# A change to a kernel

A Trainium2 kernel in Tile. Each change is traced through the code before it is run; then its result is given, and at the end why.

## The reference

~~~python
import numpy as np
def setup_inputs():
    B, N = 8, 2176
    return {
        "a": np.random.randn(B, N, N).astype(np.float32),
        "b": np.random.randn(B, N, N).astype(np.float32),
    }
def reference(a, b):
    prod = np.matmul(a, b)
    traces = np.diagonal(prod, axis1=1, axis2=2).sum(axis=-1)
    return traces.astype(np.float32)
import numpy as _np_drawn
_drawn = setup_inputs
def setup_inputs():
    _np_drawn.random.seed(228853995)
    return _drawn()
~~~

## The kernel

This version passes the check below.

~~~python
from contextlib import ExitStack
import concourse.bass as bass
import concourse.tile as tile
from concourse import mybir
from concourse._compat import with_exitstack
class Counted:
    def __init__(self, nc, name):
        self.sem, self.count = nc.alloc_semaphore(name), 0
    def by(self, ins, n=1):
        ins.then_inc(self.sem, n)
        self.count += n
        return self.count
@with_exitstack
def kernel_body(
    ctx: ExitStack,
    tc: tile.TileContext,
    a: bass.AP,
    b: bass.AP,
    out: bass.AP,
):
    nc = tc.nc
    P = 128
    BATCH, N, N2 = a.shape
    assert N == N2 and N % P == 0
    NT = N // P
    SIX, FIVE = 6, 5
    TWICE = 2 * SIX
    assert TWICE + FIVE == NT
    LAST = BATCH - 1
    bf16 = mybir.dt.bfloat16
    f32 = mybir.dt.float32
    MUL, ADD = mybir.AluOpType.mult, mybir.AluOpType.add
    SLOTS = 3
    HALF = 8 * P
    const = ctx.enter_context(tc.tile_pool(name="const", bufs=1))
    big = ctx.enter_context(tc.tile_pool(name="big", bufs=1))
    psum = ctx.enter_context(tc.tile_pool(name="psum", bufs=1, space=bass.MemoryType.PSUM))
    at = big.tile([P, NT, N], bf16, tag="at")
    a_six = big.tile([P, TWICE, N], bf16, tag="a_six")
    b_six = big.tile([P, TWICE, N], bf16, tag="b_six")
    five = big.tile([P, FIVE, N], bf16, tag="five")
    identity32 = const.tile([P, P], f32, tag="identity32")
    identity16 = const.tile([P, P], bf16, tag="identity16")
    ones = const.tile([P, 1], f32, tag="ones")
    sums = const.tile([P, 2 * LAST], f32, tag="sums")
    late = const.tile([P, 16], f32, tag="late")
    diagonal = const.tile([P, P], bf16, tag="diagonal")
    result = const.tile([P, BATCH], f32, tag="result")
    slots = [psum.tile([P, 8, P], f32, tag=f"aT{k}", name=f"aT{k}") for k in range(SLOTS)]
    trace_ps = psum.tile([P, P], f32, tag="trace")
    total = psum.tile([1, 2 * LAST + 16], f32, tag="total")
    groups = [(0, SIX), (SIX * P, SIX), (TWICE * P, FIVE)]
    def tiles_of(rows, start, m):
        words = rows.bitcast(f32)
        dst = at[:, :, start:start + P * m].rearrange("q v (p r) -> q v p r", r=m)
        pairs, singles = [], []
        for first, bm in groups:
            v = first // P
            if bm % 2 == 0:
                for t in range(bm // 2):
                    pairs.append((v + 2 * t, first // 2 + t, bm // 2))
            else:
                singles += [(v + r, first + r, bm) for r in range(bm)]
        for v, c0, step in pairs:
            yield (
                [(f32, r, words[:, r, c0:c0 + step * (P - 1) + 1:step]) for r in range(m)],
                dst[:, v:v + 2, :, :],
                lambda ps: ps[:, 0:m, :].bitcast(bf16).rearrange("q r (p s) -> q s p r", s=2),
            )
        each = 16 // m
        for at0 in range(0, len(singles), each):
            some = singles[at0:at0 + each]
            yield (
                [
                    (bf16, n * m + r, rows[:, r, c0:c0 + step * (P - 1) + 1:step])
                    for n, (_, c0, step) in enumerate(some) for r in range(m)
                ],
                dst[:, some[0][0]:some[0][0] + len(some), :, :],
                lambda ps, k=len(some): ps.bitcast(bf16).rearrange("q a b -> q (a b)")[
                    :, 0:k * m * P
                ].rearrange("q (n r p) -> q n p r", r=m, p=P),
            )
    six_tiles = [
        t for g in range(2)
        for t in tiles_of(a_six[:, g * SIX:(g + 1) * SIX, :], g * SIX * P, SIX)
    ]
    five_tiles = list(tiles_of(five, TWICE * P, FIVE))
    tiles = five_tiles + six_tiles
    EACH, HEAD = len(tiles), len(five_tiles)
    SECOND = HEAD + len(six_tiles) // 2
    on_vector = [n for n in range(EACH) if n % 4 == 2]
    on_scalar = [n for n in range(EACH) if n % 4 != 2]
    def flat(t):
        return t.rearrange("p r k -> p (r k)")
    def six(src):
        return src[0:TWICE * P, :].rearrange("(g p r) k -> p g (r k)", g=2, r=SIX)
    def rows_of(src, start, m, r0, r1):
        return src[start:start + P * m, :].rearrange("(p r) k -> p (r k)", r=m)[:, r0 * N:r1 * N]
    by_twos = "p (g r) k -> p g (r k)"
    def last_b(v):
        if v < TWICE:
            return b_six[:, v, :]
        return five[:, v - TWICE, :]
    class Piece:
        def __init__(self, v0, v1, lo=0, hi=N, parts=((0, P),)):
            self.v0, self.v1, self.lo, self.hi, self.parts = v0, v1, lo, hi, parts
            t, base = (b_six, 0) if v0 < TWICE else (five, TWICE)
            start, m = next((s, m) for s, m in groups if s <= v0 * P < s + m * P)
            r0, r1 = v0 - start // P, v1 - start // P
            assert r1 <= m and (v1 - v0 == 1 or (lo, hi) == (0, N))
            self.dst = flat(t[:, v0 - base:v1 - base, :])[:, lo:hi + (v1 - v0 - 1) * N]
            src = b[LAST, start:start + P * m, :].rearrange("(p r) k -> p (r k)", r=m)
            self.src = src[:, r0 * N + lo:(r1 - 1) * N + hi]
    pieces = [
        Piece(0, 3), Piece(3, 6), Piece(6, 9), Piece(9, 12), Piece(12, 14),
        Piece(14, 15), Piece(15, 16),
        Piece(16, 17, 4 * P, N), Piece(16, 17, P, 4 * P), Piece(16, 17, 0, P),
    ]
    shares = [
        (0, 3, 0, N), (3, 6, 0, N), (6, 9, 0, N), (9, 12, 0, N), (12, 13, 0, N), (14, 15, 0, N),
        (15, 16, HALF, N), (16, 17, 4 * P, 8 * P),
    ]
    with tc.tile_critical(no_gpsimd_drain=True) as section:
        def counted(name):
            return Counted(nc, name)
        d_a6, d_a5, d_b6, d_b5 = (counted(f"load_{x}") for x in ("a6", "a5", "b6", "b5"))
        d_half = [counted(f"half{g}") for g in range(2)]
        d_late = [counted(f"late{n}") for n in range(len(pieces))]
        zeros, ready = counted("zeros"), counted("ready")
        moved, made = nc.alloc_semaphore("moved"), nc.alloc_semaphore("made")
        free = [nc.alloc_semaphore(f"free{k}") for k in range(SLOTS)]
        scalar_done, vector_done = counted("scalar_done"), counted("vector_done")
        product, early, added = counted("product"), counted("early"), counted("added")
        parts, summed, resulted = counted("parts"), counted("summed"), counted("resulted")
        stored, idle = counted("stored"), nc.alloc_semaphore("idle")
        act, dve = nc.scalar, nc.vector
        words, middle = flat(b_six[:, 0:2, :].bitcast(f32)), N // 2
        row_in, row_cast = counted("row_in"), counted("row_cast")
        row_in.by(act.dma_start(out=words, in_=rows_of(a[0], TWICE * P, FIVE, 0, 1)), 16)
        act.wait_ge(row_in.sem, 16)
        row_cast.by(act.copy(out=five[:, 0, :middle], in_=words[:, :middle]))
        ready.by(dve.memset(ones, 1.0))
        for t in (identity32, identity16):
            zeros.by(dve.memset(t, 0.0))
        dve.wait_ge(row_in.sem, 16)
        row_cast.by(dve.tensor_copy(out=five[:, 0, middle:], in_=words[:, middle:]))
        gp = nc.gpsimd
        arrivals = []
        def fetch(count, dst, src, opens=0):
            reached = count.by(gp.dma_start(out=dst, in_=src), 16)
            if opens:
                arrivals.append((count.sem, reached, opens))
        for n in range(BATCH):
            if n == 0:
                fetch(d_a5, flat(five[:, 1:FIVE, :]), rows_of(a[0], TWICE * P, FIVE, 1, FIVE), 1)
            else:
                gp.wait_ge(product.sem, 2 * n - 1)
                fetch(d_a5, flat(five), rows_of(a[n], TWICE * P, FIVE, 0, FIVE), 1)
                gp.wait_ge(made, EACH * n)
            if n < LAST:
                fetch(d_a6, a_six.rearrange(by_twos, g=2), six(a[n]), 2)
            else:
                for g in range(2):
                    fetch(
                        d_half[g], flat(a_six[:, g * SIX:(g + 1) * SIX, :]),
                        rows_of(a[n], g * SIX * P, SIX, 0, SIX), 1,
                    )
            if n == 0:
                tc.wait_critical_data_deps()
                gp.wait_ge(zeros.sem, 2)
                for t in (identity32, identity16):
                    ready.by(gp.affine_select(
                        out=t, in_=t, compare_op=mybir.AluOpType.not_equal, fill=1.0, base=0,
                        pattern=[[-1, P]], channel_multiplier=1,
                    ))
            if n < LAST:
                gp.wait_ge(made, EACH * n + HEAD)
                fetch(d_b5, flat(five), rows_of(b[n], TWICE * P, FIVE, 0, FIVE))
                if n:
                    gp.wait_ge(product.sem, 2 * n)
                dst, src = b_six.rearrange(by_twos, g=2), six(b[n])
                fetch(d_b6, dst, src)
                continue
            gp.wait_ge(product.sem, 2 * n)
            for k, piece in enumerate(pieces):
                if piece.v0 == TWICE:
                    gp.wait_ge(made, EACH * n + HEAD)
                for p0, p1 in piece.parts:
                    fetch(d_late[k], piece.dst[p0:p1], piece.src[p0:p1])
        for _ in range(20):
            gp.sem_inc(idle)
        gp.drain()
        sp = nc.sync
        sp.wait_ge(row_cast.sem, 2)
        for sem, reached, opens in arrivals:
            sp.wait_ge(sem, reached)
            sp.sem_inc(moved, opens)
        pe = nc.tensor
        pe.addr_align(bass.FETCH_BLOCK_INSTRUCTIONS, offset=0, max_nops=0)
        pe.wait_ge(ready.sem, 3)
        for k in range(SLOTS):
            pe.sem_inc(free[k])
        with nc.Fori(0, BATCH, engines=(mybir.EngineType.PE,), hint_back_edge=True):
            for n, (moves, _, _) in enumerate(tiles):
                if n in (0, HEAD, SECOND):
                    pe.wait_ge(moved, 1).then_inc(moved, -1)
                ps = slots[n % SLOTS]
                pe.wait_ge(free[n % SLOTS], n // SLOTS + 1)
                for dtype, place, src in moves:
                    if dtype == f32:
                        last = pe.transpose(ps[:, place, :], src, identity32)
                    else:
                        ps16 = ps.bitcast(bf16).rearrange("q a b -> q (a b)")
                        last = pe.transpose(ps16[:, place * P:(place + 1) * P], src, identity16)
                last.then_inc(made, 1)
            for k in range(SLOTS):
                uses = len(range(k, EACH, SLOTS))
                pe.wait_ge(free[k], uses).then_inc(free[k], -uses)
        pe.wait_ge(product.sem, 2 * LAST)
        early.by(pe.matmul(total[:, 0:2 * LAST], ones, sums, start=True, stop=True))
        pe.wait_ge(scalar_done.sem, BATCH)
        pe.wait_ge(vector_done.sem, BATCH)
        work = []
        for k, piece in enumerate(pieces):
            for v in range(piece.v0, piece.v1):
                row = last_b(v)
                for c in range(piece.lo, piece.hi, P):
                    if not any(v0 <= v < v1 and lo <= c < hi for v0, v1, lo, hi in shares):
                        work.append((k, at[:, v, c:c + P], row[:, c:c + P]))
        waited = -1
        for w, (k, x, y) in enumerate(work):
            if k != waited:
                pe.wait_ge(d_late[k].sem, d_late[k].count)
                waited = k
            ins = pe.matmul(trace_ps, x, y, start=w == 0, stop=w == len(work) - 1)
        added.by(ins)
        for n in range(BATCH):
            for t in on_scalar:
                _, dst, view = tiles[t]
                if t == on_scalar[0] and n:
                    act.wait_ge(product.sem, 2 * n)
                act.wait_ge(made, EACH * n + t + 1)
                ins = act.copy(out=dst, in_=view(slots[t % SLOTS]))
                if t != on_scalar[-1]:
                    ins.then_inc(free[t % SLOTS], 1)
                else:
                    scalar_done.by(ins)
        def multiply_reduce(x, y, acc, out=None):
            return dve.tensor_tensor_reduce(
                out=x if out is None else out, in0=x, in1=y, scale=1.0, scalar=0.0,
                op0=MUL, op1=ADD, accum_out=acc,
            )
        for n in range(BATCH):
            for t in on_vector:
                _, dst, view = tiles[t]
                if t == on_vector[0] and n:
                    dve.wait_ge(product.sem, 2 * n)
                dve.wait_ge(made, EACH * n + t + 1)
                ins = dve.tensor_copy(out=dst, in_=view(slots[t % SLOTS]))
                if t != on_vector[-1]:
                    ins.then_inc(free[t % SLOTS], 1)
                else:
                    vector_done.by(ins)
            dve.wait_ge(vector_done.sem, n + 1).then_inc(free[on_vector[-1] % SLOTS], 1)
            if n == LAST:
                continue
            dve.wait_ge(scalar_done.sem, n + 1).then_inc(free[on_scalar[-1] % SLOTS], 1)
            for k, (load, full, t, v0) in enumerate((
                (d_b5, 16 * (n + 1), five, TWICE), (d_b6, 16 * (n + 1), b_six, 0),
            )):
                dve.wait_ge(load.sem, full)
                product.by(multiply_reduce(
                    flat(at[:, v0:v0 + t.shape[1], :]), flat(t), sums[:, 2 * n + k:2 * n + k + 1],
                ))
        dve.wait_ge(early.sem, 1)
        dve.reduce_sum(
            out=result[:1, 0:LAST],
            in_=total[:, 0:2 * LAST].rearrange("o (b n) -> o b n", n=2),
            axis=mybir.AxisListType.X,
        )
        copied = {2: EACH * LAST + SECOND + 8, 4: None}
        for cols, (v0, v1, lo, hi) in enumerate(shares):
            k = next(k for k, p in enumerate(pieces) if p.v0 <= v0 < p.v1 and p.lo <= lo < p.hi)
            assert v1 <= pieces[k].v1 and hi <= pieces[k].hi
            if copied.get(cols):
                dve.wait_ge(made, copied[cols])
            elif cols in copied:
                dve.wait_ge(scalar_done.sem, BATCH)
            dve.wait_ge(d_late[k].sem, d_late[k].count)
            if v1 - v0 > 1:
                x, y = flat(at[:, v0:v1, :]), flat(b_six[:, v0:v1, :])
            else:
                x, y = at[:, v0, lo:hi], last_b(v0)[:, lo:hi]
            parts.by(multiply_reduce(x, y, late[:, cols:cols + 1]))
        cols = len(shares)
        dve.wait_ge(added.sem, 1)
        parts.by(multiply_reduce(identity32, trace_ps, late[:, cols:cols + 1], out=diagonal))
        cols += 1
        pe.wait_ge(parts.sem, cols)
        summed.by(pe.matmul(
            total[:, 2 * LAST:2 * LAST + cols], ones, late[:, :cols], start=True, stop=True,
        ))
        dve.wait_ge(summed.sem, 1)
        resulted.by(dve.reduce_sum(
            out=result[:1, LAST:], in_=total[:, 2 * LAST:2 * LAST + cols],
            axis=mybir.AxisListType.X,
        ))
        act.wait_ge(resulted.sem, 1)
        stored.by(act.dma_start(
            out=out.rearrange("(a b) -> a b", a=1), in_=result[:1, :],
        ), 16)
    landed = gp.to_reg(16)
    awaited = gp.wait_ge(stored.sem, landed).then_inc(stored.sem, 1)
    tc.add_manual_dep(
        awaited.ins, section.name,
        mybir.DependencyInfo(mybir.DependencyClass.NoSync, mybir.DependencyReason.DATA),
    )
_INS = ['a', 'b']
_OUTS = [((8,), 'float32')]
def kernel(**inputs):
    import numpy as _np
    import concourse.bacc as _bacc
    import concourse.tile as _tile
    from concourse import mybir as _mybir
    from concourse.bass_utils import run_bass_kernel_spmd as _run
    nc = _bacc.Bacc("TRN2", target_bir_lowering=False, num_devices=1)
    arrays, args = {}, []
    for name in _INS:
        a = _np.ascontiguousarray(inputs[name])
        if a.dtype.kind in "iu":
            a = a.astype(_np.int64)
        arrays[f"in_{name}_dram"] = a
        args.append(nc.dram_tensor(f"in_{name}_dram", a.shape, _mybir.dt.from_np(a.dtype), kind="ExternalInput").ap())
    for i, (shape, dtype) in enumerate(_OUTS):
        dt = _mybir.dt.from_np(_np.dtype(dtype))
        args.append(nc.dram_tensor(f"out_{i}_dram", shape, dt, kind="ExternalOutput").ap())
    with _tile.TileContext(nc) as tc:
        kernel_body(tc, *args)
    r = _run(nc, [arrays], core_ids=[0])
    got = tuple(r.results[0][f"out_{i}_dram"] for i in range(len(_OUTS)))
    return got[0]
~~~

## The check

Each version is built for the chip and then run in the instruction-level simulator with its race detector on. The run must end, and the outputs must be finite and agree with the reference within bounds. A version can fail by a data race, a semaphore race, a deadlock, NaN or inf, wrong values, a read of memory that it has not written, or a refusal by the build. The simulator fills memory that was never written with NaN and refuses most reads of bytes that still belong to an earlier tile. Tile gives a tile its slot at its first write; tiles of one tag take their slots in the order in which the code first writes them, while other ready work may be reordered; a deadlock over slots is found when the kernel is built.

## Change 1, to the kernel above

~~~diff
--- before.py
+++ after.py
@@ -27,28 +27,31 @@
     TWICE = 2 * SIX
     assert TWICE + FIVE == NT
     LAST = BATCH - 1
+    A_FIVE, A_SIXES = 0, (FIVE * P, FIVE * P + SIX * P)
+    CUT = A_SIXES[1]
     bf16 = mybir.dt.bfloat16
     f32 = mybir.dt.float32
     MUL, ADD = mybir.AluOpType.mult, mybir.AluOpType.add
-    SLOTS = 3
+    SLOTS, PRODUCTS = 3, 3
     HALF = 8 * P
     const = ctx.enter_context(tc.tile_pool(name="const", bufs=1))
     big = ctx.enter_context(tc.tile_pool(name="big", bufs=1))
     psum = ctx.enter_context(tc.tile_pool(name="psum", bufs=1, space=bass.MemoryType.PSUM))
     at = big.tile([P, NT, N], bf16, tag="at")
-    a_six = big.tile([P, TWICE, N], bf16, tag="a_six")
+    a_six = big.tile([P, SIX, N], bf16, tag="a_six")
+    a_five = big.tile([P, FIVE, N], bf16, tag="a_five")
     b_six = big.tile([P, TWICE, N], bf16, tag="b_six")
-    five = big.tile([P, FIVE, N], bf16, tag="five")
+    b_five = big.tile([P, FIVE, N], bf16, tag="b_five")
     identity32 = const.tile([P, P], f32, tag="identity32")
     identity16 = const.tile([P, P], bf16, tag="identity16")
     ones = const.tile([P, 1], f32, tag="ones")
-    sums = const.tile([P, 2 * LAST], f32, tag="sums")
+    sums = const.tile([P, PRODUCTS * LAST], f32, tag="sums")
     late = const.tile([P, 16], f32, tag="late")
     diagonal = const.tile([P, P], bf16, tag="diagonal")
     result = const.tile([P, BATCH], f32, tag="result")
     slots = [psum.tile([P, 8, P], f32, tag=f"aT{k}", name=f"aT{k}") for k in range(SLOTS)]
     trace_ps = psum.tile([P, P], f32, tag="trace")
-    total = psum.tile([1, 2 * LAST + 16], f32, tag="total")
+    total = psum.tile([1, PRODUCTS * LAST + 16], f32, tag="total")
     groups = [(0, SIX), (SIX * P, SIX), (TWICE * P, FIVE)]
     def tiles_of(rows, start, m):
         words = rows.bitcast(f32)
@@ -80,16 +83,14 @@
                     :, 0:k * m * P
                 ].rearrange("q (n r p) -> q n p r", r=m, p=P),
             )
-    six_tiles = [
-        t for g in range(2)
-        for t in tiles_of(a_six[:, g * SIX:(g + 1) * SIX, :], g * SIX * P, SIX)
-    ]
-    five_tiles = list(tiles_of(five, TWICE * P, FIVE))
-    tiles = five_tiles + six_tiles
+    five_tiles = list(tiles_of(a_five, A_FIVE, FIVE))
+    six_tiles = [list(tiles_of(a_six, start, SIX)) for start in A_SIXES]
+    tiles = five_tiles + six_tiles[0] + six_tiles[1]
     EACH, HEAD = len(tiles), len(five_tiles)
-    SECOND = HEAD + len(six_tiles) // 2
-    on_vector = [n for n in range(EACH) if n % 4 == 2]
-    on_scalar = [n for n in range(EACH) if n % 4 != 2]
+    SECOND = HEAD + len(six_tiles[0])
+    assert len(six_tiles[0]) % SLOTS == 0
+    on_vector = [n for n in range(EACH) if n % 4 == 3]
+    on_scalar = [n for n in range(EACH) if n % 4 != 3]
     def flat(t):
         return t.rearrange("p r k -> p (r k)")
     def six(src):
@@ -100,11 +101,11 @@
     def last_b(v):
         if v < TWICE:
             return b_six[:, v, :]
-        return five[:, v - TWICE, :]
+        return b_five[:, v - TWICE, :]
     class Piece:
         def __init__(self, v0, v1, lo=0, hi=N, parts=((0, P),)):
             self.v0, self.v1, self.lo, self.hi, self.parts = v0, v1, lo, hi, parts
-            t, base = (b_six, 0) if v0 < TWICE else (five, TWICE)
+            t, base = (b_six, 0) if v0 < TWICE else (b_five, TWICE)
             start, m = next((s, m) for s, m in groups if s <= v0 * P < s + m * P)
             r0, r1 = v0 - start // P, v1 - start // P
             assert r1 <= m and (v1 - v0 == 1 or (lo, hi) == (0, N))
@@ -112,19 +113,26 @@
             src = b[LAST, start:start + P * m, :].rearrange("(p r) k -> p (r k)", r=m)
             self.src = src[:, r0 * N + lo:(r1 - 1) * N + hi]
     pieces = [
-        Piece(0, 3), Piece(3, 6), Piece(6, 9), Piece(9, 12), Piece(12, 14),
+        Piece(0, 3), Piece(3, 5), Piece(5, 6), Piece(6, 9), Piece(9, 12), Piece(12, 14),
         Piece(14, 15), Piece(15, 16),
         Piece(16, 17, 4 * P, N), Piece(16, 17, P, 4 * P), Piece(16, 17, 0, P),
     ]
+    BEFORE, LEAVE = 2, 8
     shares = [
-        (0, 3, 0, N), (3, 6, 0, N), (6, 9, 0, N), (9, 12, 0, N), (12, 13, 0, N), (14, 15, 0, N),
-        (15, 16, HALF, N), (16, 17, 4 * P, 8 * P),
+        (0, 0, 3, 0, CUT), (1, 3, 5, 0, CUT), (2, 5, 6, 0, CUT), (2, 0, 6, CUT, N),
+        (3, 6, 9, 0, N), (4, 9, 11, 0, N), (6, 14, 15, 0, N), (7, 15, 16, HALF, N),
+        (8, 16, 17, 4 * P, 8 * P),
     ]
+    def on_vector_engine(v, c):
+        return any(v0 <= v < v1 and lo <= c < hi for _, v0, v1, lo, hi in shares)
+    words, middle = flat(b_six[:, 0:2, :].bitcast(f32)), N // 2
+    nc.scalar.dma_start(out=words, in_=rows_of(a[0], A_FIVE, FIVE, 0, 1))
+    nc.scalar.copy(out=a_five[:, 0, :middle], in_=words[:, :middle])
+    nc.vector.tensor_copy(out=a_five[:, 0, middle:], in_=words[:, middle:])
     with tc.tile_critical(no_gpsimd_drain=True) as section:
         def counted(name):
             return Counted(nc, name)
         d_a6, d_a5, d_b6, d_b5 = (counted(f"load_{x}") for x in ("a6", "a5", "b6", "b5"))
-        d_half = [counted(f"half{g}") for g in range(2)]
         d_late = [counted(f"late{n}") for n in range(len(pieces))]
         zeros, ready = counted("zeros"), counted("ready")
         moved, made = nc.alloc_semaphore("moved"), nc.alloc_semaphore("made")
@@ -133,38 +141,39 @@
         product, early, added = counted("product"), counted("early"), counted("added")
         parts, summed, resulted = counted("parts"), counted("summed"), counted("resulted")
         stored, idle = counted("stored"), nc.alloc_semaphore("idle")
-        act, dve = nc.scalar, nc.vector
-        words, middle = flat(b_six[:, 0:2, :].bitcast(f32)), N // 2
-        row_in, row_cast = counted("row_in"), counted("row_cast")
-        row_in.by(act.dma_start(out=words, in_=rows_of(a[0], TWICE * P, FIVE, 0, 1)), 16)
-        act.wait_ge(row_in.sem, 16)
-        row_cast.by(act.copy(out=five[:, 0, :middle], in_=words[:, :middle]))
-        ready.by(dve.memset(ones, 1.0))
-        for t in (identity32, identity16):
-            zeros.by(dve.memset(t, 0.0))
-        dve.wait_ge(row_in.sem, 16)
-        row_cast.by(dve.tensor_copy(out=five[:, 0, middle:], in_=words[:, middle:]))
+        class Stay:
+            def __init__(self, which):
+                self.which, self.eng = which, nc.engines[which]
+                self.regs = nc.alloc_registers(f"stay_{which.name}", engines=(which,))
+                nc.regs_mov(self.regs, 0)
+                self.head = f"stay_{which.name}_head"
+                self.eng.br(self.head)
+                nc.switch_bb(self.head)
+            def mark(self):
+                self.at = self.eng.mark_branch_hint_location()
+            def end(self):
+                after = f"stay_{self.which.name}_after"
+                self.eng.br_lt(self.regs, 0, on_true=self.head, on_false=after).branch_hint(self.at)
+                nc.switch_bb(after)
         gp = nc.gpsimd
+        gp_stays = Stay(mybir.EngineType.Pool)
+        gp_stays.mark()
         arrivals = []
-        def fetch(count, dst, src, opens=0):
+        def fetch(count, dst, src, opens=False):
             reached = count.by(gp.dma_start(out=dst, in_=src), 16)
             if opens:
-                arrivals.append((count.sem, reached, opens))
+                arrivals.append((count.sem, reached))
+        def fetch_six(n, g):
+            fetch(d_a6, flat(a_six), rows_of(a[n], A_SIXES[g], SIX, 0, SIX), True)
+        def fetch_pieces(some):
+            for k in some:
+                fetch(d_late[k], pieces[k].dst, pieces[k].src)
         for n in range(BATCH):
-            if n == 0:
-                fetch(d_a5, flat(five[:, 1:FIVE, :]), rows_of(a[0], TWICE * P, FIVE, 1, FIVE), 1)
-            else:
-                gp.wait_ge(product.sem, 2 * n - 1)
-                fetch(d_a5, flat(five), rows_of(a[n], TWICE * P, FIVE, 0, FIVE), 1)
+            r0 = 0 if n else 1
+            fetch(d_a5, flat(a_five[:, r0:, :]), rows_of(a[n], A_FIVE, FIVE, r0, FIVE), True)
+            if n:
                 gp.wait_ge(made, EACH * n)
-            if n < LAST:
-                fetch(d_a6, a_six.rearrange(by_twos, g=2), six(a[n]), 2)
-            else:
-                for g in range(2):
-                    fetch(
-                        d_half[g], flat(a_six[:, g * SIX:(g + 1) * SIX, :]),
-                        rows_of(a[n], g * SIX * P, SIX, 0, SIX), 1,
-                    )
+            fetch_six(n, 0)
             if n == 0:
                 tc.wait_critical_data_deps()
                 gp.wait_ge(zeros.sem, 2)
@@ -173,51 +182,72 @@
                         out=t, in_=t, compare_op=mybir.AluOpType.not_equal, fill=1.0, base=0,
                         pattern=[[-1, P]], channel_multiplier=1,
                     ))
+            else:
+                gp.wait_ge(product.sem, PRODUCTS * n - 1)
             if n < LAST:
-                gp.wait_ge(made, EACH * n + HEAD)
-                fetch(d_b5, flat(five), rows_of(b[n], TWICE * P, FIVE, 0, FIVE))
-                if n:
-                    gp.wait_ge(product.sem, 2 * n)
-                dst, src = b_six.rearrange(by_twos, g=2), six(b[n])
-                fetch(d_b6, dst, src)
-                continue
-            gp.wait_ge(product.sem, 2 * n)
-            for k, piece in enumerate(pieces):
-                if piece.v0 == TWICE:
-                    gp.wait_ge(made, EACH * n + HEAD)
-                for p0, p1 in piece.parts:
-                    fetch(d_late[k], piece.dst[p0:p1], piece.src[p0:p1])
+                fetch(d_b6, b_six.rearrange(by_twos, g=2), six(b[n]))
+            else:
+                fetch_pieces(range(BEFORE))
+            gp.wait_ge(made, EACH * n + SECOND)
+            fetch_six(n, 1)
+            if n:
+                gp.wait_ge(product.sem, PRODUCTS * n)
+            if n < LAST:
+                fetch(d_b5, flat(b_five), rows_of(b[n], TWICE * P, FIVE, 0, FIVE))
+            else:
+                fetch_pieces(range(BEFORE, len(pieces)))
         for _ in range(20):
             gp.sem_inc(idle)
         gp.drain()
         sp = nc.sync
-        sp.wait_ge(row_cast.sem, 2)
-        for sem, reached, opens in arrivals:
+        for sem, reached in arrivals:
             sp.wait_ge(sem, reached)
-            sp.sem_inc(moved, opens)
+            sp.sem_inc(moved, 1)
         pe = nc.tensor
-        pe.addr_align(bass.FETCH_BLOCK_INSTRUCTIONS, offset=0, max_nops=0)
+        class Loop:
+            def __init__(self, name, turns):
+                self.name, self.turns = name, turns
+                self.regs = nc.alloc_registers(name, engines=(mybir.EngineType.PE,))
+                nc.regs_mov(self.regs, 0)
+                pe.br(f"{name}_head")
+                nc.switch_bb(f"{name}_head")
+            def mark(self):
+                self.at = pe.mark_branch_hint_location()
+            def end(self):
+                nc.regs_alu(self.regs, self.regs, 1, op=ADD)
+                pe.br_lt(
+                    self.regs, self.turns, on_true=f"{self.name}_head", on_false=f"{self.name}_end",
+                ).branch_hint(self.at)
+                nc.switch_bb(f"{self.name}_end")
+        def transposes(some, base):
+            pe.wait_ge(moved, 1).then_inc(moved, -1)
+            uses = [0] * SLOTS
+            for n, (moves, _, _) in enumerate(some):
+                k = (base + n) % SLOTS
+                uses[k] += 1
+                pe.wait_ge(free[k], uses[k])
+                for dtype, place, src in moves:
+                    if dtype == f32:
+                        last = pe.transpose(slots[k][:, place, :], src, identity32)
+                    else:
+                        ps16 = slots[k].bitcast(bf16).rearrange("q a b -> q (a b)")
+                        last = pe.transpose(ps16[:, place * P:(place + 1) * P], src, identity16)
+                last.then_inc(made, 1)
+            for k in range(SLOTS):
+                pe.sem_inc(free[k], -uses[k])
         pe.wait_ge(ready.sem, 3)
         for k in range(SLOTS):
             pe.sem_inc(free[k])
-        with nc.Fori(0, BATCH, engines=(mybir.EngineType.PE,), hint_back_edge=True):
-            for n, (moves, _, _) in enumerate(tiles):
-                if n in (0, HEAD, SECOND):
-                    pe.wait_ge(moved, 1).then_inc(moved, -1)
-                ps = slots[n % SLOTS]
-                pe.wait_ge(free[n % SLOTS], n // SLOTS + 1)
-                for dtype, place, src in moves:
-                    if dtype == f32:
-                        last = pe.transpose(ps[:, place, :], src, identity32)
-                    else:
-                        ps16 = ps.bitcast(bf16).rearrange("q a b -> q (a b)")
-                        last = pe.transpose(ps16[:, place * P:(place + 1) * P], src, identity16)
-                last.then_inc(made, 1)
-            for k in range(SLOTS):
-                uses = len(range(k, EACH, SLOTS))
-                pe.wait_ge(free[k], uses).then_inc(free[k], -uses)
-        pe.wait_ge(product.sem, 2 * LAST)
-        early.by(pe.matmul(total[:, 0:2 * LAST], ones, sums, start=True, stop=True))
+        batches = Loop("batches", BATCH)
+        transposes(five_tiles, 0)
+        halves = Loop("halves", 2)
+        halves.mark()
+        transposes(six_tiles[0], HEAD)
+        halves.end()
+        batches.mark()
+        batches.end()
+        pe.wait_ge(product.sem, PRODUCTS * LAST)
+        early.by(pe.matmul(total[:, 0:PRODUCTS * LAST], ones, sums, start=True, stop=True))
         pe.wait_ge(scalar_done.sem, BATCH)
         pe.wait_ge(vector_done.sem, BATCH)
         work = []
@@ -225,90 +255,117 @@
             for v in range(piece.v0, piece.v1):
                 row = last_b(v)
                 for c in range(piece.lo, piece.hi, P):
-                    if not any(v0 <= v < v1 and lo <= c < hi for v0, v1, lo, hi in shares):
+                    if not on_vector_engine(v, c):
                         work.append((k, at[:, v, c:c + P], row[:, c:c + P]))
-        waited = -1
+        waited, left = -1, None
         for w, (k, x, y) in enumerate(work):
+            if k >= LEAVE and left is None:
+                pe.wait_ge(parts.sem, len(shares) - 1)
+                left = 1
             if k != waited:
                 pe.wait_ge(d_late[k].sem, d_late[k].count)
                 waited = k
             ins = pe.matmul(trace_ps, x, y, start=w == 0, stop=w == len(work) - 1)
         added.by(ins)
+        act = nc.scalar
+        act_stays = Stay(mybir.EngineType.Activation)
+        act_stays.mark()
         for n in range(BATCH):
             for t in on_scalar:
                 _, dst, view = tiles[t]
                 if t == on_scalar[0] and n:
-                    act.wait_ge(product.sem, 2 * n)
+                    act.wait_ge(product.sem, PRODUCTS * n)
                 act.wait_ge(made, EACH * n + t + 1)
                 ins = act.copy(out=dst, in_=view(slots[t % SLOTS]))
                 if t != on_scalar[-1]:
                     ins.then_inc(free[t % SLOTS], 1)
                 else:
                     scalar_done.by(ins)
+        dve = nc.vector
+        dve_stays = Stay(mybir.EngineType.DVE)
+        dve_stays.mark()
+        ready.by(dve.memset(ones, 1.0))
+        for t in (identity32, identity16):
+            zeros.by(dve.memset(t, 0.0))
         def multiply_reduce(x, y, acc, out=None):
             return dve.tensor_tensor_reduce(
                 out=x if out is None else out, in0=x, in1=y, scale=1.0, scalar=0.0,
                 op0=MUL, op1=ADD, accum_out=acc,
             )
-        for n in range(BATCH):
-            for t in on_vector:
+        def copies(n, some):
+            for t in some:
                 _, dst, view = tiles[t]
                 if t == on_vector[0] and n:
-                    dve.wait_ge(product.sem, 2 * n)
+                    dve.wait_ge(product.sem, PRODUCTS * n)
                 dve.wait_ge(made, EACH * n + t + 1)
                 ins = dve.tensor_copy(out=dst, in_=view(slots[t % SLOTS]))
                 if t != on_vector[-1]:
                     ins.then_inc(free[t % SLOTS], 1)
                 else:
                     vector_done.by(ins)
+        def late_part(cols):
+            k, v0, v1, lo, hi = shares[cols]
+            dve.wait_ge(d_late[k].sem, d_late[k].count)
+            if v1 - v0 > 1:
+                x, y = at[:, v0:v1, lo:hi], b_six[:, v0:v1, lo:hi]
+            else:
+                x, y = at[:, v0, lo:hi], last_b(v0)[:, lo:hi]
+            parts.by(multiply_reduce(x, y, late[:, cols:cols + 1]))
+        first = [t for t in on_vector if t < SECOND]
+        second = [t for t in on_vector if t >= SECOND]
+        for n in range(LAST):
+            def product_of(k, load, x, y):
+                dve.wait_ge(load.sem, 16 * (n + 1))
+                at_col = PRODUCTS * n + k
+                product.by(multiply_reduce(x, y, sums[:, at_col:at_col + 1]))
+            copies(n, first)
+            dve.wait_ge(made, EACH * n + SECOND)
+            product_of(0, d_b6, at[:, 0:TWICE, 0:CUT], b_six[:, :, 0:CUT])
+            copies(n, second)
             dve.wait_ge(vector_done.sem, n + 1).then_inc(free[on_vector[-1] % SLOTS], 1)
-            if n == LAST:
-                continue
             dve.wait_ge(scalar_done.sem, n + 1).then_inc(free[on_scalar[-1] % SLOTS], 1)
-            for k, (load, full, t, v0) in enumerate((
-                (d_b5, 16 * (n + 1), five, TWICE), (d_b6, 16 * (n + 1), b_six, 0),
-            )):
-                dve.wait_ge(load.sem, full)
-                product.by(multiply_reduce(
-                    flat(at[:, v0:v0 + t.shape[1], :]), flat(t), sums[:, 2 * n + k:2 * n + k + 1],
-                ))
+            product_of(1, d_b6, at[:, 0:TWICE, CUT:N], b_six[:, :, CUT:N])
+            product_of(2, d_b5, flat(at[:, TWICE:NT, :]), flat(b_five))
+        copies(LAST, first)
+        dve.wait_ge(made, EACH * LAST + SECOND)
+        late_part(0)
+        late_part(1)
+        copies(LAST, second[:1])
+        late_part(2)
+        copies(LAST, second[1:])
+        dve.wait_ge(made, EACH * BATCH)
+        for cols in range(3, 6):
+            late_part(cols)
         dve.wait_ge(early.sem, 1)
         dve.reduce_sum(
             out=result[:1, 0:LAST],
-            in_=total[:, 0:2 * LAST].rearrange("o (b n) -> o b n", n=2),
+            in_=total[:, 0:PRODUCTS * LAST].rearrange("o (b n) -> o b n", n=PRODUCTS),
             axis=mybir.AxisListType.X,
         )
-        copied = {2: EACH * LAST + SECOND + 8, 4: None}
-        for cols, (v0, v1, lo, hi) in enumerate(shares):
-            k = next(k for k, p in enumerate(pieces) if p.v0 <= v0 < p.v1 and p.lo <= lo < p.hi)
-            assert v1 <= pieces[k].v1 and hi <= pieces[k].hi
-            if copied.get(cols):
-                dve.wait_ge(made, copied[cols])
-            elif cols in copied:
-                dve.wait_ge(scalar_done.sem, BATCH)
-            dve.wait_ge(d_late[k].sem, d_late[k].count)
-            if v1 - v0 > 1:
-                x, y = flat(at[:, v0:v1, :]), flat(b_six[:, v0:v1, :])
-            else:
-                x, y = at[:, v0, lo:hi], last_b(v0)[:, lo:hi]
-            parts.by(multiply_reduce(x, y, late[:, cols:cols + 1]))
+        dve.wait_ge(scalar_done.sem, BATCH)
+        for cols in range(6, len(shares)):
+            late_part(cols)
         cols = len(shares)
         dve.wait_ge(added.sem, 1)
         parts.by(multiply_reduce(identity32, trace_ps, late[:, cols:cols + 1], out=diagonal))
         cols += 1
         pe.wait_ge(parts.sem, cols)
         summed.by(pe.matmul(
-            total[:, 2 * LAST:2 * LAST + cols], ones, late[:, :cols], start=True, stop=True,
+            total[:, PRODUCTS * LAST:PRODUCTS * LAST + cols], ones, late[:, :cols], start=True, stop=True,
         ))
         dve.wait_ge(summed.sem, 1)
         resulted.by(dve.reduce_sum(
-            out=result[:1, LAST:], in_=total[:, 2 * LAST:2 * LAST + cols],
+            out=result[:1, LAST:], in_=total[:, PRODUCTS * LAST:PRODUCTS * LAST + cols],
             axis=mybir.AxisListType.X,
         ))
+        dve_stays.end()
         act.wait_ge(resulted.sem, 1)
         stored.by(act.dma_start(
             out=out.rearrange("(a b) -> a b", a=1), in_=result[:1, :],
         ), 16)
+        act_stays.end()
+        gp.wait_ge(resulted.sem, 1)
+        gp_stays.end()
     landed = gp.to_reg(16)
     awaited = gp.wait_ge(stored.sem, landed).then_inc(stored.sem, 1)
     tc.add_manual_dep(
~~~

### Trace

1. Hunks in order:
   - Constants: `A_FIVE`, `A_SIXES`, `CUT`, `PRODUCTS = 3`. SBUF tiles `a_six` (now 6 rows), new `a_five`, and `b_five` for `five`. `sums` gets 21 columns, `total` 37.
   - `tiles`: five A rows groups first, then two sixes read from the same `a_six`. `on_vector` becomes `n % 4 == 3`.
   - `pieces` (11) and `shares` (9, with piece index).
   - The load and cast of row 0 move before the critical section. `row_in`, `row_cast` and `d_half` go.
   - `Stay` blocks on Pool, Activation and DVE. The gpsimd fetch order is rewritten. SP loses its `row_cast` wait.
   - PE: two nested `Loop`s, and `sem_inc(free[k], -uses[k])`.
   - PE tail: `parts` wait at `LEAVE`. DVE: three products per batch, and a new last batch.
   - Ends: `gp.wait_ge(resulted.sem, 1)` and the never-taken back branches.

2. Space. SBUF per partition: `at` 73984, `a_six` 26112, `a_five` 21760, `b_six` 52224, `b_five` 21760, in all 195840 bytes against 200192 before. PSUM: three slots of 4096 bytes (6 banks), plus `trace` and `total`, makes 8 banks. `total` uses 37 × 4 = 148 bytes.

3. Layout. A rows 0..639 go to `at` columns 0..639, then 640..1407, then 1408..2175. `CUT` = 640 + 768 = 1408. The v axis still follows `groups`, which are B's rows, and `b_five` holds B rows 1536 on. The sum of the elementwise products of `at` and B is still the trace. The value mapping holds.

4. Tile counts. m=5: 6 pairs, then ceil(5/3)=2 singles tiles, 8. m=6: 6 pairs plus 3 tiles, 9. `EACH`=26, `HEAD`=8, `SECOND`=17, 9 % 3 = 0. The inner loop starts both halves at base 8: slot 2, and 17 % 3 is also 2. Its source APs are identical because both halves read `a_six`.

5. Can `free` go wrong without the final wait? The five block uses slots 3, 3 and 2 times. Slot 2: initial 1, tile 2 waits 1, tile 5 waits 2 (copy 2 done), then −2 leaves 0 until copy 5 gives 1. Tile 8 waits 1, so copy 5 is done. In a six block, each slot waits 1, 2, 3, then −3. The value never goes negative, since the last wait already proved `uses`. The old combined wait was likewise met before the last copy, so nothing is lost. Tile 23 (slot 2) is freed through `vector_done`, tile 25 (slot 1) through `scalar_done`; tile 24 (slot 0) frees directly. In the last batch these two are not freed, and no later tile needs them.

6. `moved`: three arrivals per batch (a5, six 0, six 1), one per `transposes` call, in the same order. `halves` resets its register inside `batches_head`, so there are 2 trips in each of 8 batches, 24 consumptions for 24 arrivals.

7. Who orders row 0 of `a_five` with the transposes now that `row_cast` is gone? The casts are Tile-managed before the section. `tc.wait_critical_data_deps()` precedes the gpsimd `affine_select`s that raise `ready`, and `pe.wait_ge(ready.sem, 3)` needs both. The earlier fetches touch `a_five[:, 1:]` and `a_six`, disjoint bytes. `b_six`, holding `words`, is fetched only after that call. Its internals are not printed; its placement closes this.

8. Reuse of buffers by gpsimd. `a_five` for n: iteration n−1 already waited `made >= 26(n-1)+17`, past the 8 tiles of the five block. `a_six` first half waits `26n`; second half waits `26n+17`. `b_six` waits `3n-1`: products 0 and 1 of batch n−1, its only readers. `b_five` waits `3n`. For n=1 these are 2 and 3; for n=7, 20 and 21. `d_a6` never has two DMAs in flight, because the g1 fetch follows transposes that needed g0. `d_a5`, `d_b5` and `d_b6` are serial likewise.

9. Does `product_of(0)` read `at` before ACT has copied it? It waits only `made >= 26n+17` and reads v<12, columns below 1408. Those are tiles 0..5 and 8..13. Tile 16 needed copy 13, tile 15 copy 12, tile 14 copy 11, by slot reuse. Copies through 13 are therefore complete. Tiles 14 to 16 hold v≥12, outside the product. DVE's own tile 11 passes through `free[2]`, tile 14 and `made`, so the Trainium skill's warning in "VectorE: DVE Perf Modes", that same-engine read-after-write needs a semaphore, is met.

10. Its in-place output stays in that region. Second-half copies write columns 1408 on. Products 1 and 2 follow waits on `vector_done` and `scalar_done` n+1. ACT's next batch waits `3(n+1)`, so it cannot overwrite early.

11. Cycle check, middle batch: DVE copies 3, 7, 11, 15, waits 17, then waits d_b6, which gpsimd fetched before its own `made` wait. g1 is then fetched, and copies 19 and 23 follow. `d_b5` is fetched after product 3n, already reached. Batch n+1 copies wait 3(n+1), given by product 2. No cycle.

12. Last batch. Parts 0 and 1 use pieces 0 and 1, fetched at product 20, and v<5, column<1408. Part 2 uses piece 2, fetched after made 199 and product 21, neither depending on copy 19 or 23. After `made >= 208`, tiles 23..25 imply copies 20..22, while copies 17 to 19 were implied by 20 to 22, so pairs at all columns are there for parts 3, 4, 5 (v 0..10). Part 3 needs pieces 0, 1, 2, all waited already. Parts 6 to 8 follow `scalar_done` 8.

13. Coverage. DVE takes v0..10, v14, v15 upper nine blocks, v16 columns 512..1023. PE takes v11, v12, v13 and the rest. No cell is doubled, and the in-place DVE outputs avoid PE's cells. PE waits `scalar_done` and `vector_done` at 8 first.

14. `pe.wait_ge(parts.sem, 8)` before piece 8: DVE's shares 0..7 need `early`, which PE issued before the work list. No cycle. Final count: 9 shares plus the diagonal, 10, and 10 columns of `late` are written. `early` reads all 21 `sums` after product 21. `total` is rewritten only after DVE's first reduce, by `parts` 10.

15. Are the `Stay` branches harmful? Registers are 0 and `br_lt(…, 0)` is false, so each block runs once. Emission order keeps each engine's stream whole, with engines that do not branch passing through blocks as around the old `Fori`. Whether the builder takes these calls is not visible. The products' operands are partition plus two free dimensions, both in SBUF from partition 0.

16. Weighing: no failing step was found. The riskiest new access is `product_of(0)` behind a PE count; `pe.wait_ge(free[k], uses[k])` closes it. Remaining doubt rests on the hand-built blocks and the dependency wait. The forecast is a pass.

Verdict before the run: it passes the check (chance of passing: 85 in 100).

### Result

The version passed the check.

## Why change 1 passed

A near version deadlocked:

~~~text
DeadlockException: Deadlock detected!
simulate(): machine quiescent with 44 timeline(s) still parked — deadlock:
  core 0 I-1023: parked on SemWait { wait: SyncWait { sync_type: semaphore, id: 129, ant_name: Some("resulted"), wait_mode: sem_ge_imm, wait_value: Some(1), wait_reg: None }, receive_overhead_ns: 8 }
  core 0 I-1121: parked on SemWait { wait: SyncWait { sync_type: semaphore, id: 138, ant_name: Some("Activation_sequencer_49"), wait_mode: sem_ge_imm, wait_value: Some(1), wait_reg: None }, receive_overhead_ns: 0 }
[cut]
~~~

From that version to this one:

~~~diff
--- before.py
+++ after.py
@@ -328,10 +328,4 @@
             product_of(2, d_b5, flat(at[:, TWICE:NT, :]), flat(b_five))
         copies(LAST, first)
-        dve.wait_ge(early.sem, 1)
-        dve.reduce_sum(
-            out=result[:1, 0:LAST],
-            in_=total[:, 0:PRODUCTS * LAST].rearrange("o (b n) -> o b n", n=PRODUCTS),
-            axis=mybir.AxisListType.X,
-        )
         dve.wait_ge(made, EACH * LAST + SECOND)
         late_part(0)
@@ -343,4 +337,10 @@
         for cols in range(3, 6):
             late_part(cols)
+        dve.wait_ge(early.sem, 1)
+        dve.reduce_sum(
+            out=result[:1, 0:LAST],
+            in_=total[:, 0:PRODUCTS * LAST].rearrange("o (b n) -> o b n", n=PRODUCTS),
+            axis=mybir.AxisListType.X,
+        )
         dve.wait_ge(scalar_done.sem, BATCH)
         for cols in range(6, len(shares)):
~~~

The easiest place to break was `dve.wait_ge(early.sem, 1)`. PE issues `early` only after both loops, once all 26 tiles of the last batch are transposed. That needs one of DVE's own last copies: `second` is tiles 19 and 23, and tile 22 shares slot 1 with tile 19, so it waits on `free[1]` until copy 19. No transpose of the last batch waits for copy 23.

Here DVE issues `copies(LAST, second[:1])`, `copies(LAST, second[1:])` and `dve.wait_ge(made, EACH * BATCH)` before waiting for `early`. By then every transpose is done, product 21 was reached earlier, and PE's matmul needs nothing more from DVE.

The near version waits for `early` straight after `copies(LAST, first)`. DVE stops before copy 19, PE cannot get past tile 22, and `early` never comes. The message shows a timeline parked on `resulted` at value 1, which only DVE's final reduce raises. That is downstream of the cycle; the `early` and `free` waits are likely among the cut lines.

The deciding rule comes from the code: an engine must not wait for a result whose producer still needs that engine's later instructions. The kernel before the change obeyed it, with the `early` wait after its whole batch loop.

On a chip. No chip run of this version is shown, and a pass in the simulator leaves that open.

The trace in hindsight. No step tested the deciding order. Step 11 clears a middle batch, and step 12 walks the last batch without placing the `early` wait against copies 19 and 23. The pass was forecast with that cycle unexamined.

Step 14 is false in "DVE's shares 0..7 need `early`": shares 0 to 5 are computed before that wait, and only 6 and 7 of those follow it. Its conclusion about `parts` 8 still holds. Step 15 is inexact in giving all the products' operands two free dimensions: product 2 flattens both of its operands to one.

The tile counts 8, 9, 17 and 26, the `made` values 199 and 208, the products 20 and 21, the 195840 bytes and the 10 final parts recount correctly.

The result settles, for the simulator, step 7's unprinted dependency wait and step 15's doubt about the builder calls.

To carry over. When the last trip of a loop is unrolled on one engine and a wait stands among its pieces, check that the awaited producer needs none of the copies or slot frees which that engine issues after the wait.
